# A change to a kernel

A Trainium2 kernel in raw Bass. Each change is traced through the code before it is run; then its result is given, and at the end why.

## The inputs

From the reference program:

~~~python
D_MODEL = 1024
BATCH = 1
SEQ = 256
DEPTH = 2
N_A = DEPTH // 2
N_B = DEPTH - N_A
PLE_DIM = 256
EPS = 1e-6
NEG = -1e30
BIG = 1e30
RET_HEADS = D_MODEL // 256
RET_QK_DIM = D_MODEL // RET_HEADS
RET_V_DIM = 2 * RET_QK_DIM
RET_QK_W = RET_HEADS * RET_QK_DIM
RET_V_W = RET_HEADS * RET_V_DIM
RET_CHUNK = 128
ROPE_BASE = 10000.0
NSA_DK = 128
NSA_DV = 128
NSA_W = 2 * D_MODEL
NSA_HEADS = NSA_W // NSA_DV
NSA_GROUPS = 4
NSA_HPG = NSA_HEADS // NSA_GROUPS
NSA_KV_W = NSA_GROUPS * NSA_DK
CMP_LEN = 32
CMP_STRIDE = 16
CMP_HIDDEN = 256
SEL_BLOCK = 64
N_SEL = 16
WIN = 512
Q_BLOCK = 128
DEPTH_2 = 1
CHUNK = 128
A_GROUPS = 8
A_GROUP_DIM = D_MODEL // A_GROUPS
A_WIDTH = A_GROUPS * A_GROUP_DIM
B_HEADS = 8
B_QK_DIM = 64
B_V_DIM = 2 * B_QK_DIM
B_QK_WIDTH = B_HEADS * 2 * B_QK_DIM
B_WIDTH = B_HEADS * B_V_DIM
ROPE_THETA = 10000.0
LN_EPS = 1e-5
RMS_EPS = 1e-5
DEEPNORM_ALPHA = (2 * DEPTH_2) ** 0.25
DEEPNORM_BETA = (8 * DEPTH_2) ** -0.25
IN_WIDTH = sum(IN_SIZES)
def setup_inputs(seed=0):
    out = dict(first_inputs(seed))
    for name, value in second_inputs(seed + 1).items():
        if name != "x":
            out[name + "_2"] = value
    return out
def setup_inputs(seed=0):
    import zlib
    import numpy as np
    out = dict(_drawn_inputs(seed))
    spreads = {}
    factors = {'ret_norm': 3.101,
     'ret_gn': 6.519,
     'kv_norm': 8.0,
     'cmp_pe_k': 8.0,
     'cmp_pe_v': 26.574,
     'nsa_norm': 8.0,
     'ple_norm': 24.772,
     'final_norm': 3.001,
     'a_ln_g_2': 8.0,
     'a_ln_b_2': 45.459,
     'a_b_s_2': 8.0,
     'b_lam_q1_2': 3.611,
     'b_lam_k1_2': 8.0,
     'b_lam_q2_2': 64.0,
     'b_lam_k2_2': 64.0,
     'b_subln_g_2': 31.88}
    for name, (base, spread) in spreads.items():
        noise = np.random.default_rng([zlib.crc32(name.encode()), seed]).standard_normal(out[name].shape)
        drawn = base * np.exp(spread * noise) if base else spread * noise
        out[name] = __import__('jax').numpy.asarray(drawn.astype(out[name].dtype))
    for name, factor in factors.items():
        out[name] = (out[name] * factor).astype(out[name].dtype)
    return out
~~~

## The kernel

This version passes the check below. Parts that the changes do not touch are left out, as marked.

~~~python
from contextlib import ExitStack
import numpy as np
import concourse.bass as bass
from concourse import mybir
F32 = mybir.dt.float32
F32R = mybir.dt.float32r
I32 = mybir.dt.int32
ALU = mybir.AluOpType
ACT = mybir.ActivationFunctionType
AX_X = mybir.AxisListType.X
P = 128
D = 1024
T = 256
MT = T // P
KD = D // P
PLE = 256
EPS = 1e-6
NEG = -1e30
RH, RQK, RV = 4, 256, 512
NH, NG, HPG, DK = 16, 4, 4, 128
NSA_W = NH * DK
CMP_LEN, CMP_STRIDE, CMP_HID = 32, 16, 256
NCMP = (T - CMP_LEN) // CMP_STRIDE + 1
# ... lines 24 to 30 left out
NSA_SCALE = float(DK) ** -0.5
BH, BQK, BV = 8, 64, 128
B_SCALE = float(BQK) ** -0.5
AG = 8
EPS2 = 1e-5
LAM_INIT = 0.2
ALPHA = float(2 ** 0.25)
RAW_SLOTS = 3
SPLIT_SLOTS = 4
# ... lines 40 to 46 stand in the diff
    part = np.arange(P)
    cols = {}
    cols["ident"] = np.eye(P, dtype=f)
    causal = np.where(part[None, :] <= part[:, None], 0.0, NEG).astype(f)
    cols["causal"] = np.concatenate([np.zeros((P, P), f), causal], axis=1)
    cols["upper"] = (part[:, None] <= part[None, :]).astype(f)
# ... lines 53 to 60 left out
    half = RQK // 2
    inv_r = (f(10000.0) ** (-np.arange(half, dtype=f) / f(half))).astype(f)
# ... lines 63 to 76 left out
COLUMNS = {"ple0": KD, "kv": KD, "nsa": KD, "ple1": KD, "fin": KD, "ret_gn": RH * RV // P,
           "sub_ln": 1, "pe_k": CMP_LEN, "pe_v": CMP_LEN, "a_bs": AG}
class Plan:
# ... lines 80 to 93 left out
    def half(self, name, i, part, rows=False):
# ... lines 95 to 155 left out
    def ahead(self, upto, most=AHEAD):
# ... lines 157 to 164 left out
FIRST_CUTS = (0, 1, 2, 4, 6, 8)
# ... lines 166 to 215 left out
def tensor_order(plan):
    r, m = plan.run, plan.misc
    def norm(n, pairs=range(4)):
# ... lines 219 to 284 left out
    for g in range(NG):
# ... lines 286 to 301 left out
        plan.half(fill[3][0], fill[3][1], 1)
# ... lines 303 to 306 left out
    plan.half("nsa_out1", 3, 0)
    norm("ple1", (0, 1))
    plan.half("nsa_out1", 3, 1)
# ... lines 310 to 346 left out
    for h in range(BH):
        m("D", h, 0)
        m("D", h, 1)
# ... lines 350 to 365 left out
    plan.half("wb1", 1, 0)
    m("mT", 0)
    m("mT", 1)
    plan.half("wb1", 1, 1)
    r("wo0", [0])
    m("mT", 2)
    m("mT", 3)
    r("wo1", [0])
    for part in range(MT):
# ... lines 375 to 381 stand in the diff
        o += [("onT", h, 0), ("onT", h, 1)]
    o += [("norm", "ple0", j) for j in range(4)] + [("p", 1)]
    o += [("rows", m, half) for m in range(MT) for half in range(2)] + [("cmp", "k"), ("norm", "nsa", 0), ("norm", "nsa", 1)]
    o += [("cmp", "v"), ("norm", "nsa", 2), ("norm", "nsa", 3)]
    for g in range(NG):
        o += [("PV", g, 0), ("PV", g, 1)]
    o += [("p", 2)]
    o += [("norm", "ple1", j) for j in range(4)]
    o += [("norm", "fin", j) for j in range(4)]
    o += [(n, j) for n in ("yaT", "obT", "mT") for j in range(4)]
# ... lines 392 to 404 stand in the diff
        return ("norm", "nsa", 2 + half)
    if name in ("kc", "vc", "ks", "vs", "kw", "vw"):
        return ("rows", 1, half)
    if name.startswith("ret_out"):
        return ("onT", i, 1)
    if name.startswith("nsa_out"):
# ... lines 411 to 415 left out
    if name.startswith("wa"):
        return ("yaT", two)
    if name.startswith("wb"):
        return ("obT", two)
    if name.startswith("wo"):
        return ("mT", two)
    return ("norm", "fin", two)
def build(nc, w, consts, ret_consts, out):
# ... lines 424 to 426 left out
    plan.slots(plan.chunk_no[("ks", 1)], plan.upto[("T", NG - 1, 1, HPG - 1)] + AHEAD)
    plan.raws()
    xt_no = xt_order()
    with ExitStack() as ctx:
# ... lines 431 to 437 left out
        xhi = {s: sb(f"xhi{s}", [P, KD, T], F32R) for s in "ABC"}
        xlo = {s: sb(f"xlo{s}", [P, KD, T], F32R) for s in "ABC"}
# ... lines 440 to 442 left out
        h = sb("h", [P, MT, D])
# ... lines 444 to 446 left out
        head = sb("head", [P, P + KD])
        cbuf = sb("cbuf", [P, sum(const_w[k] for k in CONST_ORDER + list(COLUMNS))])
        cv, at = {"ident": head[:, 0:P], "ret": head[:, P:P + KD]}, 0
        for k in CONST_ORDER + list(COLUMNS):
            cv[k] = cbuf[:, at:at + const_w[k]]
            at += const_w[k]
        ident = cv["ident"]
        gains = sb("gains", [P, 2, D])
        gain = [gains[:, i] for i in range(2)]
# ... lines 456 to 458 left out
        rstd = sb("rstd", [P, MT])
# ... lines 460 to 467 left out
        def carve(name, n, shape=None, start=None):
            a = here[0] if start is None else start
            here[0] = a + n
            assert here[0] <= ARENA, (name, here[0])
# ... lines 472 to 558 left out
        first_in = [sem(f"first_in{i}") for i in range(len(FIRST_CUTS) - 1)]
# ... lines 560 to 562 left out
        misc_full = [sem(f"misc_full{i}") for i in range(MISC)]
        operand_hi_done = sem("operand_hi_done")
        operand_ready = sem("operand_ready")
        x_in = [sem(f"x_in{i}") for i in range(MT)]
        const_in = sem("const_in")
        head_in = sem("head_in")
# ... lines 569 to 575 left out
        gain_in = [sem(f"gain_in{i}") for i in range(2)]
# ... lines 577 to 626 left out
        first_rows_out = sem("first_rows_out")
        rows_out = sem("rows_out")
        power_set = sem("power_set")
        hid_zero = sem("hid_zero")
        centred = sem("centred")
        scaled = sem("scaled")
# ... lines 633 to 646 left out
        misc_all = ctx.enter_context(nc.psum_tensor("misc", [P, MISC, HALF], F32))
        mps = [misc_all[:, i] for i in range(MISC)]
        shift = plan.misc_no[("S", 0, 0, 0)] % 2
        def bank(*name):
            return mps[(plan.misc_no[name] - shift) % MISC]
        def two_banks(*name):
            i = (plan.misc_no[name] - shift) % MISC
            assert i % 2 == 0
            return misc_all[:, i:i + 2]
        def misc_wait(eng, *name):
            i = plan.misc_no[name]
            eng.wait_ge(misc_full[i % MISC], i // MISC + 1)
# ... lines 659 to 669 left out
        freed, roots_done = {}, {}
        def signal(semaphore):
            count = [0]
            def on(ins):
                count[0] += 1
                ins.then_inc(semaphore, 1)
                return semaphore, count[0]
# ... lines 677 to 682 stand in the diff
        block = ctx.enter_context(nc.Block())
        broadcast = {"fin": (w["final_norm"].unsqueeze(0), 0), "a_g": (w["a_ln_g_2"], 1), "a_b": (w["a_ln_b_2"], 0),
                     "ln_g": (w["ln_g_2"], 1), "ln_b": (w["ln_b_2"], 0)}
        def raw_part(c):
            i, at, _ = plan.raw[c]
            return raw[i][:, at:at + len(plan.chunks[c][2]) * plan.chunks[c][3]]
        def raw_sem(c):
            return first_in[c] if c < len(first_in) else raw_in[plan.raw[c][0]]
        def cmp_x(half):
            return (xhi, xlo)[half]["A"][:].rearrange("p k t -> p (k t)").rearrange("p (l c) -> p l c", c=P)
        @block.sync
        def _(sp):
            for m in range(MT):
                sp.dma_start(h[:, m], w["x"][0, m * P:m * P + P]).then_inc(x_in[m], 16)
            for c, (key, src, ks, width, *_) in enumerate(plan.chunks):
                if plan.raw_before[c] is not None:
                    sp.wait_ge(lo_done, plan.raw_before[c] + 1)
                n = len(ks) * width
                sp.dma_start(raw_part(c).rearrange("p (k n) -> p k n", n=width), src).then_inc(raw_sem(c), 16)
                if c == 5:
                    sp.dma_start(rbuf[:, 0:trig_w], ret_consts[:, 0:trig_w]).then_inc(trig_in, 16)
                if c == 8:
                    sp.dma_start(rbuf[:, trig_w:], ret_consts[:, trig_w:]).then_inc(decay_in, 16)
                if c == 10:
# ... lines 707 to 716 stand in the diff
        @block.gpsimd
        def _(pool):
            pows = [0]
            def rsqrt(src, dst, n):
                pool.wait_ge(root_asked, pows[0] + 1)
                nc.gpsimd.tensor_tensor(dst, src, neg_half[:, 0:n], ALU.pow).then_inc(root_done, 1)
                pows[0] += 1
            def load_gain(n):
                src, slot = broadcast[n]
                pool.dma_start(gain[slot], src.to_broadcast([P, D])).then_inc(gain_in[slot], 16)
            def load_p(n):
                if n:
                    pool.wait_ge(operand_ready, xt_no[("p", n - 1)] + 1)
# ... lines 730 to 732 left out
            for m in range(MT):
                rsqrt(ms[:, m:m + 1], rstd[:, m:m + 1], 1)
            roots_done["ret"] = pows[0]
# ... lines 736 to 739 left out
            for m in range(MT):
                rsqrt(ms[:, m:m + 1], rstd[:, m:m + 1], 1)
            roots_done["ple0"] = pows[0]
            for m in range(MT):
                rsqrt(ms[:, m:m + 1], rstd[:, m:m + 1], 1)
# ... lines 745 to 751 left out
            for m in range(MT):
                rsqrt(ms[:, m:m + 1], rstd[:, m:m + 1], 1)
# ... lines 754 to 767 left out
            rsqrt(ms[:], rstd[:], MT)
# ... lines 769 to 774 left out
            load_gain("ln_g")
            load_gain("ln_b")
            for j in range(BH // 2):
                rsqrt(ms4, rs4, 4)
            for m in range(MT):
                rsqrt(ms[:, m:m + 1], rstd[:, m:m + 1], 1)
# ... lines 781 to 789 stand in the diff
            xts = [0]
            def split_until(n):
                while done[0] < min(n, len(plan.chunks)):
                    c = done[0]
                    key, _, ks, width, *_ = plan.chunks[c]
                    size = len(ks) * width
                    act.wait_ge(raw_sem(c), 16 * plan.raw[c][2])
                    if plan.slot_before[c] is not None:
                        act.wait_ge(chunk_used, plan.used_up[plan.slot_before[c]])
                    nc.scalar.activation(whi[plan.slot[c]][:, 0:size], raw_part(c), ACT.Copy).then_inc(hi_done, 1)
                    done[0] += 1
            def before_misc(*name, ahead=AHEAD):
                split_until(plan.ahead(plan.upto[name], ahead))
                misc_wait(act, *name)
            def before_block(name):
                split_until(plan.ahead(plan.upto[name]))
                block_wait(act, name)
            def hi_of(dst, src):
                nc.scalar.activation(dst, src, ACT.Copy).then_inc(operand_hi_done, 1)
                xts[0] += 1
            ssq_on, ssq_last = signal(squares_summed), []
            def square(m, nb, piece=None):
                if piece is not None:
                    act.wait_ge(residual_piece, piece)
                if ssq_last:
                    act.wait_ge(*ssq_last.pop())
                ssq_last.append(ssq_on(nc.scalar.activation(
                    junk[:, 0:HALF], h[:, m, nb * HALF:nb * HALF + HALF], ACT.Square, scale=float(D) ** -0.5,
                    accum_out=ssq[:, m, nb:nb + 1])))
# ... lines 819 to 832 stand in the diff
                                               ACT.Copy, scale=cv[n][:, k:k + 1])
                ins.then_inc(operand_hi_done, 1)
                xts[0] += 1
            def p_hi(n):
                act.wait_ge(p_rows_in, 16 * (n + 1))
                if n:
                    block_wait(act, f"emb{n - 1}_1")
                hi_of(phi[:], p_in[:])
            junk = arena[:, 8704:8704 + HALF]
            v_on, s_on, sg_on = signal(ret_values_hi), signal(ret_scores_hi), signal(ret_gate_ready)
            emb_on, sig_on = signal(ple_emb_ready), signal(ple_gate_ready)
            act.dma_start(head[:], w["head"]).then_inc(head_in, 16)
# ... lines 845 to 851 stand in the diff
                    square(m, nb)
                split_until(len(FIRST_CUTS) + m)
            def y_hi(hd):
                act.wait_ge(const_in, 16)
                for j in range(2):
                    misc_wait(act, "onT", hd, j)
                    for f in range(2):
                        k = 4 * hd + 2 * j + f
                        ins = nc.scalar.activation(xhi["BC"[k // KD]][:, k % KD], bank("onT", hd, j)[:, f * T:f * T + T],
                                                   ACT.Copy, scale=cv["ret_gn"][:, k:k + 1])
                    ins.then_inc(operand_hi_done, 1)
                    xts[0] += 1
            split_until(plan.ahead(plan.upto["ret_k1"]))
            act.wait_ge(root_done, roots_done["ret"])
            def s_hi_of(hd):
                act.wait_ge(ret_scores_decayed, hd + 1)
                s_on(nc.scalar.activation(s_hi, sTd[hd % 2], ACT.Copy))
            for hd in range(RH):
                before_block(f"ret_v{hd}")
                if hd:
                    misc_wait(act, "o", hd - 1, 1)
                for m in range(MT):
                    ins = nc.scalar.activation(v_hi[:, m], pair(f"ret_v{hd}")[m][:], ACT.Copy,
                                               scale=rstd[:, m:m + 1])
                v_on(ins)
                if hd:
                    split_until(plan.ahead(plan.upto[("onT", hd - 1, 1)]))
# ... lines 879 to 881 left out
                for m in range(MT):
                    ins = nc.scalar.activation(sg[hd % 2][:, m], pair(f"ret_g{hd}")[m][:], ACT.Silu,
                                               scale=rstd[:, m:m + 1])
                freed[f"ret_g{hd}"] = sg_on(ins)
            misc_wait(act, "o", RH - 1, 1)
            p_hi(0)
            split_until(plan.ahead(plan.upto[("onT", RH - 1, 1)]))
            y_hi(RH - 1)
            def emb_copy(n, i):
                if n != 1:
                    split_until(plan.ahead(plan.upto[f"emb{n}_{i}"]))
                block_wait(act, f"emb{n}_{i}")
                for m in range(MT):
                    ins = nc.scalar.activation(embs[n][:, m, i * HALF:i * HALF + HALF],
                                               pair(f"emb{n}_{i}")[m][:], ACT.Copy)
                freed[f"emb{n}_{i}"] = emb_on(ins)
            def ple_gate(n):
                act.wait_ge(root_done, roots_done[("ple0", "ple1", "fin")[n]])
                roots = (rstd, rstd, root_fin)[n]
                for i in range(2):
                    name = f"ple{n}_{i}"
                    split_until(plan.ahead(plan.upto[name], AHEAD if n else AHEAD - i))
                    for m in range(MT):
                        tile_wait(act, name, m)
                        freed[name] = sig_on(nc.scalar.activation(sig[i][:, m], pair(name)[m][:], ACT.Sigmoid,
                                                                  scale=roots[:, m:m + 1]))
# ... lines 908 to 911 left out
            split_until(plan.ahead(plan.upto[("norm", "ple0", 0)]))
            squares(0, 0)
            norm_hi("ple0", "A", (0, 1))
            split_until(plan.ahead(plan.upto["ret_out1"]))
# ... lines 916 to 918 left out
            norm_hi("ple0", "A", (2, 3))
# ... lines 920 to 929 left out
            def sparse_attention():
# ... lines 931 to 952 left out
                def cmp_hi(i):
# ... lines 954 to 956 left out
                    ins.then_inc(operand_hi_done, 1)
# ... lines 958 to 972 left out
                def rows_hi(j, g, s):
                    m, k0 = divmod(KD // 2 * j, KD)
                    misc_wait(act, "norm", "kv", j)
# ... lines 976 to 979 left out
                    ins.then_inc(operand_hi_done, 1)
# ... lines 981 to 1029 left out
                def gate(g):
                    name = f"nsa_g{g}"
                    before_block(name)
                    if g >= 2:
                        act.wait_ge(operand_ready, xt_no[("PV", g - 2, 1)] + 1)
# ... lines 1035 to 1038 left out
                def probsT(g, qt):
                    for kind in (("s0", "w0", "c"), ("s0", "s1", "w0", "w1", "c"))[qt]:
                        misc_wait(act, "PT", g, qt, kind)
# ... lines 1042 to 1078 left out
            def second_block():
# ... lines 1080 to 1095 left out
                def half(t, i):
# ... lines 1097 to 1101 left out
                for i in range(2):
                    block_to(f"ua{i}", half(ua, i), ACT.Gelu, ua_on)
# ... lines 1104 to 1106 left out
                trig_on(nc.scalar.activation(turns[3], turns[2], ACT.Sin, scale=0.5))
                split_until(plan.ahead(plan.upto["za0"]))
                act.wait_ge(residual_piece, 20)
                def gated_a(j):
                    before_misc("yaT", j)
                    hi_of(xhi["B"][:, 2 * j:2 * j + 2, :], bank("yaT", j).rearrange("p (k t) -> p k t", k=2))
                for i in range(2):
                    block_to(f"za{i}", half(za, i), ACT.Silu, zt_on)
                for j in range(4):
                    gated_a(j)
                def to_heads(which, i):
                    dst = {"qT": q2T, "kT": k2T}[which]
                    for j in range(2):
                        before_misc(which, i, j)
                        k = 4 * i + 2 * j
                        freed[(which, i, j)] = qkT_on(nc.scalar.activation(
                            dst[:, k:k + 2, :], bank(which, i, j)[:].rearrange("p (k t) -> p k t", k=2), ACT.Copy))
                for i in range(2):
                    to_heads("qT", i)
                    block_to(f"vh{i}", half(vh, i), ACT.Copy, vh_on)
# ... lines 1127 to 1130 left out
                def gate_tmp(name):
                    u = gt[0]
                    gt[0] += 1
                    split_until(plan.ahead(plan.upto[name]))
# ... lines 1135 to 1137 left out
                def exps(hd):
                    act.wait_ge(diff_scores_ready, 4 * hd + 4)
                    for mp in range(2):
                        for qt in range(2):
                            src = scores_of(hd, mp, qt)
                            j = 2 * mp + qt
                            ins = nc.scalar.activation(src, src, ACT.Exp, bias=nm[hd % 2][:, j:j + 1], scale=-1.0,
                                                       accum_out=ls[hd % 2][:, j:j + 1])
                    dx_on(ins)
                start = [i for i, st in enumerate(plan.sched) if st == ("misc", ("D", 0, 0))][0]
                for st in plan.sched[start:]:
                    if st[0] == "chunk":
                        name, last = st[1], st[4]
                        if last and name[:2] == "zb":
                            i = int(name[2])
                            block_to(name, half(sz, i), ACT.Silu, sz_on)
# ... lines 1154 to 1157 left out
                    if kind == "D" and st[1][2] == 1:
                        split_until(plan.ahead(plan.upto[st[1]]))
                        exps(j)
                    elif kind == "aT":
                        before_misc("aT", j)
                        freed[("aT", j)] = aT_on(nc.scalar.activation(aT[j % 2], bank("aT", j)[:, 0:384], ACT.Copy))
                    elif kind == "ob":
                        before_misc("ob", j)
                        ob_on(nc.scalar.activation(ob, bank("ob", j)[:], ACT.Copy))
                    elif kind == "obT":
                        before_misc("obT", j)
                        nc.scalar.activation(xhi["C"][:, 2 * j:2 * j + 2, :],
                                             bank("obT", j).rearrange("p (k t) -> p k t", k=2),
                                             ACT.Copy, scale=sub_gain).then_inc(operand_hi_done, 1)
                        xts[0] += 1
                    elif kind == "mT":
                        before_misc("mT", j)
                        hi_of(xhi["B"][:, 2 * j:2 * j + 2, :], bank("mT", j).rearrange("p (k t) -> p k t", k=2))
# ... lines 1176 to 1183 stand in the diff
            done = [0]
            xts = [0]
            n_pow = [0]
            step_on, h_on, sT_on, on_on = (signal(dve_step), signal(residual_piece), signal(ret_scores_ready),
                                                 signal(ret_rows_ready))
            xt_on, rope_on, xn_on = signal(operand_ready), signal(ret_rotated), signal(rows_normed)
            def split_until(n):
                while done[0] < min(n, len(plan.chunks)):
                    c = done[0]
                    key, _, ks, width, *_ = plan.chunks[c]
                    size = len(ks) * width
                    dve.wait_ge(hi_done, c + 1)
                    nc.vector.tensor_tensor(wlo[plan.slot[c]][:, 0:size], raw_part(c),
                                            whi[plan.slot[c]][:, 0:size].bitcast(F32),
                                            ALU.subtract).then_inc(lo_done, 1)
                    done[0] += 1
# ... lines 1200 to 1203 left out
            def before_misc(*name, ahead=AHEAD):
                split_until(plan.ahead(plan.upto[name], ahead))
                misc_wait(dve, *name)
            def before_block(name):
                split_until(plan.ahead(plan.upto[name]))
                block_wait(dve, name)
            def lo_of(name, dst, src, hi):
                assert xt_no[name] == xts[0], name
                xts[0] += 1
                dve.wait_ge(operand_hi_done, xts[0])
                ins = nc.vector.tensor_tensor(dst, src, hi.bitcast(F32), ALU.subtract)
                return xt_on(ins)
# ... lines 1216 to 1218 left out
                return root_done, n_pow[0]
            def norm_stats(n, m):
                dve.wait_ge(squares_summed, 4 * NORMS.index(n) + (3 + m if n != "ret" else 2 + 2 * m))
                return ask_pow(nc.vector.scalar_tensor_tensor(out=ms[:, m:m + 1], in0=ssq[:, m, 0:1], scalar=EPS,
                                                              in1=ssq[:, m, 1:2], op0=ALU.add, op1=ALU.add))
# ... lines 1224 to 1237 stand in the diff
                xts[0] += 1
                dve.wait_ge(operand_hi_done, xts[0])
                for k in (2 * j, 2 * j + 1):
                    ins = nc.vector.scalar_tensor_tensor(
                        out=xlo[s][:, k], in0=bank("norm", n, j)[:, (k % 2) * T:(k % 2) * T + T],
                        scalar=cv[n][:, k:k + 1], in1=xhi[s][:, k].bitcast(F32), op0=ALU.mult, op1=ALU.subtract)
                freed[("norm", n, j)] = xt_on(ins)
            def p_lo(n):
                lo_of(("p", n), plo[:], p_in[:], phi[:])
            def residual(names, n, s):
                for i, name in enumerate(names):
                    split_until(plan.ahead(plan.upto[name], AHEAD - i if n == "ple0" else AHEAD))
                    for m in range(MT):
                        tile_wait(dve, name, m)
                        piece = h[:, m, i * HALF:i * HALF + HALF]
                        freed[name] = h_on(nc.vector.tensor_tensor(piece, piece, pair(name)[m][:], ALU.add))
                    if i == 0:
                        norm_lo(n, s, (0, 1))
                for m in range(MT):
                    norm_stats(n, m)
                norm_lo(n, s, (2, 3))
            def ple_add(n, norm):
                for i in range(2):
                    split_until(plan.ahead(plan.upto[f"ple{n}_{i}"], AHEAD - i if norm == "kv" else AHEAD))
                    dve.wait_ge(ple_emb_ready, 2 * n + 2 if n < 2 else 6)
                    for m in range(MT):
# ... lines 1264 to 1266 left out
                        if norm == "kv" and i == 1 and m == 1:
                            norm_rows(norm, 0, asked)
                        piece = h[:, m, i * HALF:i * HALF + HALF]
                        if norm:
                            h_on(nc.vector.tensor_tensor(piece, piece, s, ALU.add))
                        else:
                            h_on(nc.vector.scalar_tensor_tensor(out=piece, in0=piece, scalar=ALPHA, in1=s,
                                                                op0=ALU.mult, op1=ALU.add))
# ... lines 1275 to 1281 stand in the diff
            for m in range(MT):
                ins = nc.vector.tensor_scalar(rope1[:, m * P:m * P + P], ident, rstd[:, m:m + 1], None, ALU.mult)
            signal(roots_spread)(ins)
            split_until(plan.chunk_no[("ret_k0", 1)] + 1)
            misc_wait(dve, "roots")
            dve.wait_ge(trig_in, 16)
            for k in ("cos", "sin"):
                freed[("roots",)] = link(nc.vector.tensor_tensor(rc[k], rc[k], bank("roots")[:, 0:T], ALU.mult))
            two = [P, 2, T]
            cos2, sin2 = rc["cos"].unsqueeze(1).to_broadcast(two), rc["sin"].unsqueeze(1).to_broadcast(two)
            for i in range(2):
                for which, dst in (("q", ret_qT), ("k", ret_kT)):
                    name = f"ret_{which}{i}"
                    before_block(name)
                    for j in range(2):
# ... lines 1297 to 1301 left out
                        nc.vector.tensor_tensor(dst[:, k], rope1[:, 0:T], rope2[:, T:2 * T], ALU.subtract)
                        ins = nc.vector.tensor_tensor(dst[:, k + 1], rope1[:, T:2 * T], rope2[:, 0:T], ALU.add)
                        dve.wait_ge(*rope_on(ins))
            v_on, sd_on = signal(ret_values_ready), signal(ret_scores_decayed)
            def values_lo(hd):
                before_block(f"ret_v{hd}")
                dve.wait_ge(root_done, roots_done["ret"])
                dve.wait_ge(ret_values_hi, hd + 1)
                for m in range(MT):
                    ins = nc.vector.scalar_tensor_tensor(
                        out=v_lo[:, m], in0=pair(f"ret_v{hd}")[m][:], scalar=rstd[:, m:m + 1],
                        in1=v_hi[:, m].bitcast(F32), op0=ALU.mult, op1=ALU.subtract)
                freed[f"ret_v{hd}"] = v_on(ins)
            def scores_lo(hd):
                dve.wait_ge(ret_scores_hi, hd + 1)
                sT_on(nc.vector.tensor_tensor(s_lo, sTd[hd % 2], s_hi.bitcast(F32), ALU.subtract))
            def decay(hd):
                before_misc("sT", hd)
                dve.wait_ge(decay_in, 16)
                ps = bank("sT", hd)
# ... lines 1322 to 1325 left out
            def group_norm(hd):
                for m in range(MT):
                    before_misc("o", hd, m)
                    link(nc.vector.bn_stats(stat[:, 0, m], bank("o", hd, m)[:]))
                    link(nc.vector.bn_aggr(aggr[:, m], stat[:, 0, m]))
                asked = ask_pow(nc.vector.tensor_scalar(small[:, 0:2], aggr[:, :, 1], EPS, None, ALU.add))
                dve.wait_ge(ret_gate_ready, hd + 1)
                if hd:
                    misc_wait(dve, "onT", hd - 1, 1)
                for m in range(MT):
                    freed[("o", hd, m)] = link(nc.vector.scalar_tensor_tensor(
                        out=on[:, m], in0=bank("o", hd, m)[:], scalar=aggr[:, m, 0:1], in1=sg[hd % 2][:, m],
                        op0=ALU.subtract, op1=ALU.mult))
                dve.wait_ge(*asked)
# ... lines 1340 to 1342 left out
            def gated(hd):
                for j in range(2):
                    before_misc("onT", hd, j)
                    assert xt_no["onT", hd, j] == xts[0]
                    xts[0] += 1
                    dve.wait_ge(operand_hi_done, xts[0])
                    for f in range(2):
                        k = 4 * hd + 2 * j + f
                        x = "BC"[k // KD]
                        ins = nc.vector.scalar_tensor_tensor(
                            out=xlo[x][:, k % KD], in0=bank("onT", hd, j)[:, f * T:f * T + T],
# ... lines 1354 to 1368 left out
            def sparse_attention():
                blk_on, sc_on, pr_on, yg_on = (
                    signal(blocks_ready), signal(scores_done), signal(probs_ready), signal(group_gated_ready))
                def cmp_lo(i):
# ... lines 1373 to 1375 left out
                    dve.wait_ge(operand_hi_done, xts[0])
# ... lines 1377 to 1382 left out
                def blocks(i, name):
# ... lines 1384 to 1386 left out
                    for b in range(2):
# ... lines 1388 to 1391 left out
                        add = pe_rows.unsqueeze(2).unsqueeze(3).to_broadcast([P, CMP_LEN, 2, NCMP])
# ... lines 1393 to 1395 left out
                def keys_lo(name, at_, n):
                    dve.wait_ge(keys_hi_ready, n)
                    for b in range(2):
                        src = pair(name)[b][:].rearrange("p (a t) -> p a t", a=2)
                        two = slice(2 * b, 2 * b + 2)
# ... lines 1401 to 1426 left out
                def rows_lo(j, g, s):
                    assert xt_no[("rows", *divmod(j, 2)) if g == "kv" else ("norm", g, j)] == xts[0]
                    xts[0] += 1
                    dve.wait_ge(operand_hi_done, xts[0])
                    m, k0 = divmod(KD // 2 * j, KD)
                    for k in range(k0, k0 + KD // 2):
                        to = slice(m * P, m * P + P)
# ... lines 1434 to 1439 left out
                asked = norm_stats("kv", 1)
# ... lines 1441 to 1473 left out
                def scores(g, qt, heads=range(HPG)):
                    K = T if qt else P
                    mask = cv["causal"][:, T - K:T].rearrange("p (b k) -> p b k", k=P)
                    for hd in heads:
                        if qt:
                            misc_wait(dve, "S", g, qt, hd)
                            misc_wait(dve, "T", g, qt, hd)
                            ps = two_banks("S", g, qt, hd)
                        else:
                            misc_wait(dve, "S", g, qt, hd)
                            ps = bank("S", g, qt, hd).unsqueeze(1)
                        for a in range(2):
                            j = 3 * hd + 1 + a
                            sc_on(nc.vector.tensor_tensor_reduce(
                                out=prob[qt][:, hd, a, 0:K].rearrange("p (b k) -> p b k", k=P),
                                in0=ps[:, :, a * P:a * P + P], in1=mask,
                                scale=-NSA_SCALE, scalar=3e38, op0=ALU.add, op1=ALU.min,
                                accum_out=nmax[qt][:, j:j + 1]))
                        reached = sc_on(nc.vector.tensor_tensor_reduce(
                            out=probc[qt][:, hd, 0:NCMP], in0=ps[:, 0, 2 * P:2 * P + NCMP],
                            in1=cv["cmp_mask"][:, qt * NCMP:(qt + 1) * NCMP],
                            scale=-NSA_SCALE, scalar=3e38, op0=ALU.add, op1=ALU.min,
# ... lines 1496 to 1516 left out
                def gated_g(g, qt):
                    misc_wait(dve, "PV", g, qt)
# ... lines 1519 to 1548 left out
            def second_block():
# ... lines 1550 to 1557 left out
                for m in range(MT):
                    asked = norm_stats("fin", m)
                norm_lo("fin", "A", (2, 3))
                dve.wait_ge(gain_in[0], 16)
                dve.wait_ge(*asked)
# ... lines 1563 to 1582 left out
                for nb in range(2):
                    split_until(plan.ahead(plan.upto[f"va{nb}"]))
                    dve.wait_ge(gelu_va_ready, nb + 1)
# ... lines 1586 to 1589 left out
                asked = ask_pow(nc.vector.tensor_scalar(ms[:], aggr[:, :, 1], EPS2, None, ALU.add))
                dve.wait_ge(gain_in[1], 16)
# ... lines 1592 to 1594 left out
                dve.wait_ge(*asked)
                dve.wait_ge(gain_in[0], 32)
# ... lines 1597 to 1650 left out
                def scores(hd, mp):
                    before_misc("D", hd, mp)
                    ps = bank("D", hd, mp)
                    for qt in range(2):
                        K = (qt + 1) * P
                        j = 2 * mp + qt
                        reached = d_on(nc.vector.tensor_tensor_reduce(
                            out=scores_of(hd, mp, qt), in0=ps[:, qt * P:qt * P + K], in1=cv["causal"][:, T - K:T],
                            scale=-B_SCALE, scalar=3e38, op0=ALU.add, op1=ALU.min,
# ... lines 1660 to 1679 left out
                start = [i for i, st in enumerate(plan.sched) if st == ("misc", ("D", 0, 0))][0]
                for st in plan.sched[start:]:
                    if st[0] == "chunk":
# ... lines 1683 to 1693 left out
                        elif name[:2] == "wb":
                            g = gate_ready(name)
                            cols = slice(int(name[2]) * HALF, int(name[2]) * HALF + HALF)
                            for m in range(MT):
# ... lines 1698 to 1700 left out
                                m_on(nc.vector.tensor_tensor(merged[:, m, cols], merged[:, m, cols], gb, ALU.add))
                        continue
                    kind, j = st[1][0], st[1][1]
                    if kind == "D":
# ... lines 1705 to 1707 left out
                    elif kind == "ob":
                        split_until(plan.ahead(plan.upto[st[1]]))
                        dve.wait_ge(ob_copied, j + 1)
                        ps = bank("ob", j)
                        link(nc.vector.tensor_tensor(ps[:], ps[:], ob, ALU.mult))
                        freed[("ob", j)] = link(nc.vector.tensor_reduce(
                            ms4, ps[:].rearrange("p (a v) -> p a v", a=4), AX_X, ALU.add))
                        dve.wait_ge(*ask_pow(nc.vector.tensor_scalar(ms4, ms4, 1.0 / BV, EPS2, ALU.mult, ALU.add)))
# ... lines 1716 to 1723 left out
                    elif kind == "obT":
                        before_misc("obT", j)
                        two = slice(2 * j, 2 * j + 2)
                        assert xt_no["obT", j] == xts[0]
                        xts[0] += 1
                        dve.wait_ge(operand_hi_done, xts[0])
                        freed[("obT", j)] = xt_on(nc.vector.scalar_tensor_tensor(
                            out=xlo["C"][:, two, :], in0=bank("obT", j).rearrange("p (k t) -> p k t", k=2),
                            scalar=sub_gain, in1=xhi["C"][:, two, :].bitcast(F32), op0=ALU.mult, op1=ALU.subtract))
                    elif kind == "mT":
                        before_misc("mT", j)
                        freed[("mT", j)] = lo_of(("mT", j), xlo["B"][:, 2 * j:2 * j + 2, :],
                                                 bank("mT", j).rearrange("p (k t) -> p k t", k=2),
                                                 xhi["B"][:, 2 * j:2 * j + 2, :])
                def scaled_rows(m, b):
                    piece = h[:, m, b * HALF:b * HALF + HALF]
                    out_on(nc.vector.scalar_tensor_tensor(
                        out=piece, in0=piece, scalar=rstd[:, m:m + 1], in1=gain[0][:, b * HALF:b * HALF + HALF],
                        op0=ALU.mult, op1=ALU.add))
                split_until(len(plan.chunks))
                for m in range(MT):
                    for nb in range(2):
                        name = f"wo{nb}"
                        tile_wait(dve, name, m)
# ... lines 1748 to 1764 stand in the diff
        @block.tensor
        def _(pe):
            def operand(blk, k, m0, m1):
                s = blk["xt"]
                if s == "P":
                    return phi[:, k, m0:m1], plo[:, k, m0:m1]
                if len(s) == 2:
                    s, k = s[k // KD], k % KD
                return xhi[s][:, k, m0:m1], xlo[s][:, k, m0:m1]
            def chunk(name, i, first, last, part=None, rows=False):
                blk = plan.blocks[name]
                key, _, ks, width, off, cols, _ = blk["chunks"][i]
# ... lines 1777 to 1781 left out
                n = len(ks) * width
# ... lines 1783 to 1786 left out
                if blk["orient"] == "nat" and (last or rows):
                    for m in range(MT):
# ... lines 1789 to 1791 left out
                        if rows:
                            pe.wait_ge(operand_ready, xt_no["rows", m, i] + 1)
                            first = i == 0
                        for j, k in enumerate(ks):
                            if m == 0 and not rows:
                                pe.wait_ge(operand_ready, xt_no[xt_needed(name, i, j)] + 1)
# ... lines 1798 to 1800 left out
                            ins = nc.tensor.matmul(o, xl, hi[:, j, off:off + cols], start=False, stop=last and j == len(ks) - 1)
# ... lines 1802 to 1805 left out
                for j, k in enumerate(ks):
                    if part is not None and j // 2 != part:
                        continue
                    if xt_needed(name, i, j) != needed:
                        needed = xt_needed(name, i, j)
                        pe.wait_ge(operand_ready, xt_no[needed] + 1)
                    start, stop = first and j == 0, last and j == len(ks) - 1
# ... lines 1813 to 1841 left out
            def transposes(dst, srcs):
                for i, (s, n) in enumerate(srcs):
                    ins = nc.tensor.transpose(dst[:, i * P:i * P + P], s, ident)
                return ins
            def misc(name):
                kind = name[0]
                ps = bank(*name)
                i = plan.misc_no[name]
                if i >= MISC:
                    pe.wait_ge(*freed[misc_names[i - MISC]])
                if kind == "norm":
# ... lines 1853 to 1868 stand in the diff
                            m, k0 = divmod(KD // 2 * j, KD)
                            pe.wait_ge(rows_normed, m + 1)
                            parts = [(xn_kv[:, m, k * P:k * P + P], P) for k in range(k0, k0 + KD // 2)]
                        else:
                            pe.wait_ge(residual_piece, 4 * (NORMS.index(name[1]) - 1) + MT * (1 + j // 2))
                            parts = [(h[:, m, k * P:k * P + P], P) for k in (2 * j, 2 * j + 1) for m in range(MT)]
# ... lines 1875 to 1886 left out
                elif kind == "o":
# ... lines 1888 to 1890 left out
                    for a in range(m + 1):
                        at_ = (m + a) * P
                        sh, sl = s_hi[:, at_:at_ + P], s_lo[:, at_:at_ + P]
# ... lines 1894 to 1901 left out
                elif kind == "hidT":
                    pe.wait_ge(hidden_copied, name[1] + 1)
                    for k in range(2):
                        ins = nc.tensor.matmul(ps[:, k * HIDW:(k + 1) * HIDW], hid[0:CMP_ROWS, k * P:k * P + P],
                                               cv["cmp_sum"][0:CMP_ROWS], start=True, stop=True)
                elif kind == "bgT":
                    pe.wait_ge(branch_gates_ready, 1)
                    for m in range(MT):
                        ins = nc.tensor.transpose(ps[:, m * 3 * NH:(m + 1) * 3 * NH], hid[0:3 * NH, m * P:m * P + P],
                                                  ident[0:3 * NH, 0:3 * NH])
# ... lines 1912 to 1964 left out
                elif kind == "sa":
# ... lines 1966 to 1968 left out
                    for gg in range(2):
                        g = 2 * j + gg
                        for n in range(MT):
                            at_ = (gg * MT + n) * P
# ... lines 1973 to 1984 left out
                elif kind in ("qT", "kT"):
                    half, j = name[1:]
                    which = int(kind == "kT")
                    pe.wait_ge(rotated_ready, 4 * half + 2 * which + 2)
# ... lines 1989 to 2017 left out
                ins.then_inc(misc_full[i % MISC], 1)
# ... lines 2019 to 2068 left out
~~~

## The check

Each version is built for the chip and then run in the instruction-level simulator with its race detector on. The run must end, and the outputs must be finite and agree with the reference within bounds. A version can fail by a data race, a semaphore race, a deadlock, NaN or inf, wrong values, a read of memory that it has not written, or a refusal by the build. The simulator fills memory that was never written with NaN and refuses most reads of bytes that still belong to an earlier tile.

## Change 1, to the kernel above

~~~diff
--- before.py
+++ after.py
@@ -40,7 +40,7 @@
 AHEAD = 3
 CH = 2048
 MISC = 4
-WARM = (4, 3)
+WARM = (4, 1)
 HALF = 512
 def shape_constants():
     f = np.float32
@@ -375,7 +375,7 @@
         plan.half("wo0", 1, part)
         plan.half("wo1", 1, part)
 def xt_order():
-    o = [("norm", "ret", j) for j in range(4)]
+    o = [("norm", "ret", k) for k in range(KD)]
     for h in range(RH):
         if h == RH - 1:
             o += [("p", 0)]
@@ -392,13 +392,13 @@
     return {n: i for i, n in enumerate(o)}
 def xt_needed(name, i, j):
     if name == "ret_q0":
-        return ("norm", "ret", (FIRST_CUTS[i] + j) // 2)
+        return ("norm", "ret", FIRST_CUTS[i] + j)
     half = min(i, 1)
     two = 2 * half + j // 2
     pairs = {"ret_q": "ret", "ret_k": "ret", "ret_v": "ret", "ret_g": "ret", "ple0_": "ple0", "ple1_": "ple1"}
     for k, n in pairs.items():
         if name.startswith(k):
-            return ("norm", n, two)
+            return ("norm", n, 2 * two + 1 if n == "ret" else two)
     if name == "nsa_b":
         return ("norm", "nsa", 2 + j // 4)
     if name.startswith("nsa_q") or name.startswith("nsa_g"):
@@ -677,6 +677,9 @@
             return on
         NORMS = ["ret", "ple0", "kv", "ple1", "fin"]
         ones = gains[:, 0, 0:P]
+        def first_columns(k):
+            at_ = k // 4 * T
+            return bank("norm", "ret", k % 4)[:, at_:at_ + T]
         def scores_of(hd, mp, qt):
             at_ = mp * P if qt == 0 else 2 * P + mp * T
             return pd[hd % 2][:, at_:at_ + (qt + 1) * P]
@@ -707,10 +710,7 @@
                     sp.dma_start(cbuf[:], consts).then_inc(const_in, 16)
             for i in range(2 * MT):
                 m, half = divmod(i, 2)
-                if i == 1:
-                    sp.wait_ge(first_rows_out, 1)
-                else:
-                    sp.wait_ge(rows_out, 1 + i // 2 + i // 3)
+                sp.wait_ge((first_rows_out, rows_out)[m], half + 1)
                 sp.dma_start(out[0, m * P:m * P + P, half * HALF:half * HALF + HALF],
                              h[:, m, half * HALF:half * HALF + HALF]).then_inc(stored, 16)
             sp.wait_ge(stored, 16 * 2 * MT)
@@ -781,9 +781,11 @@
                 if m == 0:
                     roots_done["out"] = pows[0]
                     pool.wait_ge(gain_in[0], 48)
-                    pool.wait_ge(scaled, 1)
-                    piece = h[:, 0, HALF:D]
-                    nc.gpsimd.tensor_tensor(piece, piece, gain[0][:, HALF:D], ALU.add).then_inc(first_rows_out, 1)
+                    for b in range(2):
+                        pool.wait_ge(scaled, b + 1)
+                        piece = h[:, 0, b * HALF:b * HALF + HALF]
+                        nc.gpsimd.tensor_tensor(piece, piece, gain[0][:, b * HALF:b * HALF + HALF], ALU.add)\
+                            .then_inc(first_rows_out, 1)
         @block.scalar
         def _(act):
             done = [0]
@@ -819,14 +821,18 @@
             def squares(first, nb):
                 for m in range(MT):
                     square(m, nb, first + nb * MT + m + 1)
+            def first_norm_hi():
+                for k in range(KD):
+                    misc_wait(act, "norm", "ret", k % 4)
+                    if k >= 4:
+                        act.wait_ge(operand_ready, xt_no["norm", "ret", k - 4] + 1)
+                    nc.scalar.activation(xhi["A"][:, k], first_columns(k), ACT.Copy, scale=cv["ret"][:, k:k + 1])                        .then_inc(operand_hi_done, 1)
+                    xts[0] += 1
+                    split_until(sum(cut <= k for cut in FIRST_CUTS))
             def norm_hi(n, s, pairs=range(4)):
-                if n == "ret":
-                    split_until(1)
                 for j in pairs:
-                    before_misc("norm", n, j, ahead=0 if n == "ret" else 1 + j // 2)
+                    before_misc("norm", n, j, ahead=1 + j // 2)
                     norm_hi_pair(n, s, j)
-                    if n == "ret":
-                        split_until(j + 2)
             def norm_hi_pair(n, s, j):
                 for k in (2 * j, 2 * j + 1):
                     ins = nc.scalar.activation(xhi[s][:, k], bank("norm", n, j)[:, (k % 2) * T:(k % 2) * T + T],
@@ -845,7 +851,7 @@
             act.wait_ge(warm_set, 1)
             nc.scalar.activation(ssq[:, 0, 0:1], gains[:, 0, 0:1], ACT.Copy)
             act.wait_ge(head_in, 16)
-            norm_hi("ret", "A")
+            first_norm_hi()
             for m in range(MT):
                 act.wait_ge(x_in[m], 16)
                 for nb in range(2):
@@ -1176,8 +1182,9 @@
                 split_until(len(plan.chunks))
                 act.wait_ge(centred, 1)
                 act.wait_ge(root_done, roots_done["out"])
-                piece = h[:, 0, HALF:D]
-                nc.scalar.activation(piece, piece, ACT.Copy, scale=rstd[:, 0:1]).then_inc(scaled, 1)
+                for b in range(2):
+                    piece = h[:, 0, b * HALF:b * HALF + HALF]
+                    nc.scalar.activation(piece, piece, ACT.Copy, scale=rstd[:, 0:1]).then_inc(scaled, 1)
             second_block()
         @block.vector
         def _(dve):
@@ -1224,14 +1231,19 @@
             def norm_rows(n, m, asked):
                 dve.wait_ge(*asked)
                 xn_on(nc.vector.tensor_scalar(xn_kv[:, m], h[:, m], rstd[:, m:m + 1], None, ALU.mult))
+            def first_norm_lo():
+                for k in range(KD):
+                    assert xt_no["norm", "ret", k] == xts[0]
+                    xts[0] += 1
+                    dve.wait_ge(operand_hi_done, xts[0])
+                    freed[("norm", "ret", k % 4)] = xt_on(nc.vector.scalar_tensor_tensor(
+                        out=xlo["A"][:, k], in0=first_columns(k),
+                        scalar=cv["ret"][:, k:k + 1], in1=xhi["A"][:, k].bitcast(F32), op0=ALU.mult, op1=ALU.subtract))
+                    split_until(sum(cut <= k for cut in FIRST_CUTS))
             def norm_lo(n, s, pairs=range(4)):
-                if n == "ret":
-                    split_until(1)
                 for j in pairs:
-                    before_misc("norm", n, j, ahead=0 if n == "ret" else AHEAD if (n, j) == ("ple0", 0) else 1 + j // 2)
+                    before_misc("norm", n, j, ahead=AHEAD if (n, j) == ("ple0", 0) else 1 + j // 2)
                     norm_lo_pair(n, s, j)
-                    if n == "ret":
-                        split_until(j + 2)
             def norm_lo_pair(n, s, j):
                 name = ("norm", n, j)
                 assert xt_no[name] == xts[0], name
@@ -1275,7 +1287,7 @@
                         if norm == "kv" and i == 1 and m == 0:
                             asked = norm_stats(norm, 0)
             nc.vector.memset(gains[:, 0, 0:T], 1.0).then_inc(warm_set, 1)
-            norm_lo("ret", "A")
+            first_norm_lo()
             norm_stats("ret", 0)
             asked = norm_stats("ret", 1)
             dve.wait_ge(*asked)
@@ -1748,17 +1760,14 @@
                         piece = h[:, m, nb * HALF:nb * HALF + HALF]
                         freed[name] = link(nc.vector.tensor_tensor(piece, piece, pair(name)[m][:], ALU.add))
                         link(nc.vector.bn_stats(stat[:, nb, m], piece))
-                        if m and nb == 0:
-                            dve.wait_ge(*asked)
-                            dve.wait_ge(gain_in[0], 48)
-                            scaled_rows(0, 0)
                     link(nc.vector.bn_aggr(aggr[:, m], stat[:, :, m, :]))
                     asked = ask_pow(nc.vector.tensor_scalar(ms[:, m:m + 1], aggr[:, m, 1:2], EPS2, None, ALU.add))
                     dve.wait_ge(gain_in[1], 32)
                     centred_on(nc.vector.scalar_tensor_tensor(out=h[:, m], in0=h[:, m], scalar=aggr[:, m, 0:1],
                                                               in1=gain[1], op0=ALU.subtract, op1=ALU.mult))
-                    dve.wait_ge(centred, m + 1)
+                dve.wait_ge(centred, MT)
                 dve.wait_ge(*asked)
+                dve.wait_ge(gain_in[0], 48)
                 for b in range(2):
                     scaled_rows(1, b)
             second_block()
@@ -1853,16 +1862,14 @@
                     j = name[2]
                     if name[1] == "ret":
                         if j == 0:
-                            for m in range(MT):
+                            pe.wait_ge(head_in, 16)
+                            for m, ks in ((0, (0, 4, 1, 5, 2)), (1, (0, 4)), (0, (6, 3, 7)), (1, (1, 5, 2, 6, 3, 7))):
                                 pe.wait_ge(x_in[m], 16)
-                                if m == 0:
-                                    pe.wait_ge(head_in, 16)
-                                for k in range(KD):
-                                    to = bank("norm", "ret", k // 2)
-                                    at_ = (k % 2) * T + m * P
-                                    ins = nc.tensor.transpose(to[:, at_:at_ + P], h[:, m, k * P:k * P + P], ident)
-                                    if m and k % 2:
-                                        ins.then_inc(misc_full[k // 2], 1)
+                                for k in ks:
+                                    ins = nc.tensor.transpose(first_columns(k)[:, m * P:m * P + P],
+                                                              h[:, m, k * P:k * P + P], ident)
+                                    if m and k >= 4:
+                                        ins.then_inc(misc_full[k % 4], 1)
                         return
                     else:
                         if name[1] == "kv":
~~~

### Trace

1. Hunks in order.
- `WARM` goes from (4, 3) to (4, 1); its users are not printed.
- `xt_order` gives "norm","ret" eight entries, and `xt_needed` is re-indexed to match.
- `first_columns(k)` views bank k % 4 at column k // 4 * T.
- SP's store waits use `(first_rows_out, rows_out)[m]`, value half + 1.
- Pool adds both halves of `h[:, 0]`, with two increments of `first_rows_out`.
- ACT gets `first_norm_hi` and a two-half scaling with two increments of `scaled`.
- DVE gets `first_norm_lo`. Its tail loses `scaled_rows(0, 0)` and the per-m `centred` wait.
- PE transposes in a mixed order and signals `misc_full[k % 4]`.

2. WARM. How these two numbers are spent is left out, so nothing can be traced beyond a smaller count. No printed line makes a semaphore value depend on it.

3. Numbering. "norm","ret" now takes 0..7, and everything later moves up by 4. ACT adds to `xts` eight times beside eight `operand_hi_done` increments, and DVE does so eight times with `assert xt_no["norm", "ret", k] == xts[0]`. Later hi/lo pairs therefore stay aligned, since they count from `xts`. For `ret_q0`, cuts (0,1,2,4,6,8) give chunk 2, j = 1 as k = 3, and chunk 4, j = 1 as k = 7. For the other ret blocks, `2 * two + 1` with two = 0, 1, 2, 3 gives 1, 3, 5, 7. Chunk 0 with j = 0 or 1 reads k = 0 or 1 and waits for k = 1; chunk 1 with j = 3 reads k = 7 and waits for 7. Each wait covers the column read. Any unprinted wait that still takes `xt_no["norm","ret",3]` in its old sense, as the last of ret, would now cover only columns 0 to 3; no printed line has one.

4. PE transposes. Bank b holds columns b (0..255) and b + 4 (256..511): 512 fp32, exactly one bank. The order is m0: 0,4,1,5,2; m1: 0,4; m0: 6,3,7; m1: 1,5,2,6,3,7. Does each increment come last in its bank?
- Bank 0: m0 k0, m0 k4, m1 k0, m1 k4, increment on the last.
- Bank 1: m0 1, 5, then m1 1, 5, increment.
- Bank 2: m0 2, m0 6, m1 2, m1 6.
- Bank 3: m0 3, m0 7, m1 3, m1 7.
All four increments are on the final write. All 16 (m, k) pairs appear once: m0 has 5 + 3 and m1 has 2 + 6. `head_in` precedes the use of `ident`, and `x_in[m]` is waited at each group. The Trainium skill's TensorE page says matmuls complete in program order, so one increment covers the earlier writes. Transposes into disjoint columns accumulate nothing.

5. Bank collisions. ACT reads bank 0 after `misc_full[0]` reaches 1, while PE is still writing banks 1 to 3; these are different banks. Can ACT at k = 4 read bank 0 while DVE reads column 0 of that bank? The PSUM page counts even two reads as a collision. ACT waits `operand_ready >= xt_no[...k - 4] + 1`, which is 1 at k = 4, and that is DVE's finish of k = 0. DVE's read of k = 4 waits `operand_hi_done` 5, after ACT's read. At k = 7 ACT waits for 4. For k < 4, DVE reads bank k only after ACT's read of bank k, while ACT moves to bank k + 1. The alternation holds for all eight.

6. DVE lost its own `misc_full` wait in this phase. It reads `first_columns(k)` and `cv["ret"]` after `operand_hi_done >= k + 1`. ACT issued that activation only after `misc_full` and `head_in`, so the PE write and the DMA are ordered before it by that chain.

7. Bank reuse. `freed[("norm","ret",k % 4)]` is overwritten at k = 4..7, leaving operand_ready 5, 6, 7, 8. The tensor block is built after the vector block, so misc 4 waits for 5: DVE's last read of bank 0, itself after ACT's last. The old contents are finished with.

8. Cross-waits through the splits. `sum(cut <= k)` gives 1, 2, 3, 3, 4, 4, 5, 5 on both engines. ACT runs hi0, split0, hi1, split1, hi2, split2, hi3, then waits ready 1. DVE lo0 needs only hi 1; its split0 needs hi_done 1, already issued by ACT. At k = 5 ACT needs ready 2, and DVE needs hi 2 and its earlier split. Chunk 4 is split by ACT after hi6. If it reuses a slot of chunk 0..3, PE must use that chunk, which needs columns up to 5 at most; DVE's lo5 needs hi6 in count (k = 5), already done. SP's raw reuse waits on `lo_done` of an earlier chunk. No cycle forms. Both engines end at 5 chunks; ACT goes on to 6 and 7 as before.

9. Tail, DVE side. For m = 0: residual adds, statistics, root request, centred write with increment 1. For m = 1 the next instructions touch `h[:, 1]`, `stat[:, :, 1]`, `aggr[:, 1]` and `ms[:, 1:2]`, all disjoint from what the unwaited m = 0 write uses. Is a same-engine dependence left open by the removed wait? `scaled_rows(1, b)` reads `h[:, 1]`, and `wait_ge(centred, MT)` precedes it. `asked` is now the m = 1 root, waited before `rstd[:, 1:2]` is read. `gain_in[0]` 48 was moved down and still stands before `gain[0]` is read; slot 0's loads are fin, a_b and ln_b, so 48 is right.

10. Tail, ACT and Pool. ACT waits `centred` 1 and `root_done` for the m = 0 root, then scales both halves in place; DVE no longer writes `h[:, 0]`. Pool, after the m = 0 root, waits `scaled` 1 and 2 and adds the gain, in SBUF only. Only then does it run the m = 1 root, which DVE awaits. ACT's `scaled` needs nothing from m = 1 beyond DVE's already issued centred write; its `split_until(len(plan.chunks))` needs raw data and chunk uses, which do not depend on that root. The chain ends. Pool's write of `rstd[:, 1:2]` is disjoint from ACT's read of `rstd[:, 0:1]`.

11. Stores. `first_rows_out` takes 1, 2 from Pool. `rows_out` used to need 1, 2, 3; with `scaled_rows(0, 0)` gone it takes 1, 2 from `scaled_rows(1, b)`. SP waits first 1, first 2, rows 1, rows 2. Each wait covers its half, and each semaphore has one incrementing engine. Values are unchanged: (h - mean) * g * rstd + b for both rows.

12. Legality. `first_columns(k)[:, m * P:...]` slices a view, as `ident[0:3 * NH, ...]` does. DVE takes one PSUM tensor and one SBUF tensor; the scalar is a [P, 1] column. The long ACT line with its trailing `.then_inc` is valid Python.

13. Weighing. No fault appears in the printed lines. The riskiest new access is ACT's read of column k + 4 in a bank whose column k DVE reads; `act.wait_ge(operand_ready, xt_no["norm", "ret", k - 4] + 1)` closes it. The remaining doubt lies in the unprinted WARM use and any unprinted reference to the old ret numbering. The forecast is a pass.

Verdict before the run: it passes the check (chance of passing: 88 in 100).

### Result

The version passed the check. It also gave the right result on a Trainium2 chip.

## Why change 1 passed

A near version failed with a data race:

~~~text
PsumBankConflict: PSUM bank conflict (core 0): DVE READ(misc) and the earlier Activation READ(misc) both use PSUM bank 4, partitions 0-31, and nothing orders them: the earlier instruction is Activation instruction #5 and engine DVE is only synchronized with Activation instructions through #3.
Prior Instruction I-440 : ACT Activation wait:S[misc_full0]>=1 out=[dt.float32r@xhiA_set+256:[[2048, 128], [1, 256]]] in=[dt.float32@misc_set+256:[[2048, 128], [1, 256]], 0, dt.float32@head_set+129:[[136, 128], [1, 1]], 0] func=ActivationFunctionType.Copy  update:S[operand_hi_done]++1
[cut]
~~~

From that version to this one:

~~~diff
--- before.py
+++ after.py
@@ -678,4 +678,7 @@
         NORMS = ["ret", "ple0", "kv", "ple1", "fin"]
         ones = gains[:, 0, 0:P]
+        def first_columns(k):
+            at_ = k // 4 * T
+            return bank("norm", "ret", k % 4)[:, at_:at_ + T]
         def scores_of(hd, mp, qt):
             at_ = mp * P if qt == 0 else 2 * P + mp * T
@@ -821,8 +824,8 @@
             def first_norm_hi():
                 for k in range(KD):
-                    misc_wait(act, "norm", "ret", k // 2)
-                    hi_scaled = nc.scalar.activation(xhi["A"][:, k], bank("norm", "ret", k // 2)[:, (k % 2) * T:(k % 2) * T + T],
-                                                     ACT.Copy, scale=cv["ret"][:, k:k + 1])
-                    hi_scaled.then_inc(operand_hi_done, 1)
+                    misc_wait(act, "norm", "ret", k % 4)
+                    if k >= 4:
+                        act.wait_ge(operand_ready, xt_no["norm", "ret", k - 4] + 1)
+                    nc.scalar.activation(xhi["A"][:, k], first_columns(k), ACT.Copy, scale=cv["ret"][:, k:k + 1])                        .then_inc(operand_hi_done, 1)
                     xts[0] += 1
                     split_until(sum(cut <= k for cut in FIRST_CUTS))
@@ -1234,6 +1237,6 @@
                     xts[0] += 1
                     dve.wait_ge(operand_hi_done, xts[0])
-                    freed[("norm", "ret", k // 2)] = xt_on(nc.vector.scalar_tensor_tensor(
-                        out=xlo["A"][:, k], in0=bank("norm", "ret", k // 2)[:, (k % 2) * T:(k % 2) * T + T],
+                    freed[("norm", "ret", k % 4)] = xt_on(nc.vector.scalar_tensor_tensor(
+                        out=xlo["A"][:, k], in0=first_columns(k),
                         scalar=cv["ret"][:, k:k + 1], in1=xhi["A"][:, k].bitcast(F32), op0=ALU.mult, op1=ALU.subtract))
                     split_until(sum(cut <= k for cut in FIRST_CUTS))
@@ -1861,12 +1864,11 @@
                         if j == 0:
                             pe.wait_ge(head_in, 16)
-                            for m, ks in ((0, range(0, 5)), (1, range(0, 2)), (0, range(5, KD)), (1, range(2, KD))):
+                            for m, ks in ((0, (0, 4, 1, 5, 2)), (1, (0, 4)), (0, (6, 3, 7)), (1, (1, 5, 2, 6, 3, 7))):
                                 pe.wait_ge(x_in[m], 16)
                                 for k in ks:
-                                    to = bank("norm", "ret", k // 2)
-                                    at_ = (k % 2) * T + m * P
-                                    ins = nc.tensor.transpose(to[:, at_:at_ + P], h[:, m, k * P:k * P + P], ident)
-                                    if m and k % 2:
-                                        ins.then_inc(misc_full[k // 2], 1)
+                                    ins = nc.tensor.transpose(first_columns(k)[:, m * P:m * P + P],
+                                                              h[:, m, k * P:k * P + P], ident)
+                                    if m and k >= 4:
+                                        ins.then_inc(misc_full[k % 4], 1)
                         return
                     else:
~~~

The tightest place is the shared PSUM bank in the first norm, which ACT and DVE both read with ACT running ahead of DVE.

In the near version `bank("norm", "ret", k // 2)` put columns 0 and 1 in one bank. ACT went from column 0 to column 1 with only the split of chunk 0 between them and no wait for DVE's read of column 0, while DVE's read of column 0 waited only for the first `operand_hi_done`. The message names this: the prior ACT instruction, I-440, waits `misc_full0>=1`, reads `misc_set+256` and writes `xhiA_set+256`, which is k = 1. DVE is synchronized only through Activation #3, not #5. The message cuts off before the DVE instruction, which is likely the column 0 read.

Here `first_columns(k)` uses bank k % 4, so columns 0 to 3 lie in four banks and ACT may run ahead by up to four columns. The bank is shared only by k and k + 4. ACT's second read of it is held by `act.wait_ge(operand_ready, xt_no["norm", "ret", k - 4] + 1)`, which is 1 at k = 4 and 4 at k = 7. DVE's read of column k waits for `operand_hi_done` k + 1. PE signals each `misc_full[k % 4]` at m = 1, k >= 4, the last of that bank's four transposes.

The rule, that two engines may not touch one bank and quadrant at once even with two reads, comes from the PSUM page and agrees with the message.

The trace in hindsight. The forecast was right. Step 5 decided it: it asked whether ACT at k = 4 could meet DVE's read of column 0 in the same bank, and closed this with the `operand_ready` wait, the place where the near version raced. Steps 4, 6 and 7 closed the bank's last write, the lost `misc_full` wait and the later reuse. Step 2 rested on left-out lines for `WARM`, and step 3 left open unprinted waits on the old ret numbering; step 8's slot and raw reuse was argued without the printed slot plan. The pass settles these doubts for this version in the simulator, and the chip run gave the right result.

To carry over. When two engines read the same PSUM banks in a finer-grained pipeline, check for each pair of columns in one bank that every read by one engine is ordered with the other's, since read against read also collides. Check too that the bank's full signal follows its last write.
